# A change to a kernel

A Trainium2 kernel in Tile for eight cores. Each change is traced through the code before it is run; then its result is given, and at the end why.

## The inputs

From the reference program:

~~~python
D_MODEL = 1024
BATCH = 1
SEQ = 1024
DEPTH = 1
EPS = 1e-6
NEG_INF = -1e30
Q_BLOCK = 128
MLA_HEADS = 8
MLA_NOPE = 64
MLA_ROPE = 32
MLA_V = 64
MLA_Q_RANK = 384
MLA_KV_RANK = 256
ROPE_THETA = 10000.0
NSA_HEADS = 8
NSA_KV_HEADS = 2
NSA_REP = NSA_HEADS // NSA_KV_HEADS
NSA_DH = 64
L_CMP = 32
D_CMP = 16
CMP_HID = 128
L_SEL = 64
N_SEL = 16
W_WIN = 512
D_MIX = MLA_HEADS * MLA_V + NSA_HEADS * NSA_DH
NSA_KV = NSA_KV_HEADS * NSA_DH
D_IN = MLA_Q_RANK + MLA_KV_RANK + MLA_ROPE + NSA_HEADS * NSA_DH + 6 * NSA_KV + 3 * NSA_HEADS
D_FF = 2816
CONV_W = 3
kernel_name = 'mla_nsa_hybrid_convffn'
_drawn_inputs = setup_float32
def setup_float32(seed: int = 0) -> dict:
    key = jax.random.key(0)
    ks = jax.random.split(key, 20)
    f32 = jnp.float32
    L = DEPTH
    def nrm(k, shape, fan_in):
        return jax.random.normal(k, shape, f32) * (fan_in ** -0.5)
    def gain(k, shape):
        return 1.0 + 0.01 * jax.random.normal(k, shape, f32)
    return {
        'x': jax.random.normal(ks[0], (BATCH, SEQ, D_MODEL), f32),
        'attn_norm': gain(ks[1], (L, D_MODEL)),
        'w_in': nrm(ks[2], (L, D_MODEL, D_IN), D_MODEL),
        'q_norm': gain(ks[3], (L, MLA_Q_RANK)),
        'kv_norm': gain(ks[4], (L, MLA_KV_RANK)),
        'w_uq': nrm(ks[5], (L, MLA_Q_RANK, MLA_HEADS * (MLA_NOPE + MLA_ROPE)), MLA_Q_RANK),
        'w_ukv': nrm(ks[6], (L, MLA_KV_RANK, MLA_HEADS * (MLA_NOPE + MLA_V)), MLA_KV_RANK),
        'cmp_pos_k': 0.1 * jax.random.normal(ks[7], (L, L_CMP, NSA_DH), f32),
        'cmp_pos_v': 0.1 * jax.random.normal(ks[8], (L, L_CMP, NSA_DH), f32),
        'cmp_k_w1': nrm(ks[9], (L, L_CMP, NSA_DH, CMP_HID), L_CMP * NSA_DH),
        'cmp_k_w2': nrm(ks[10], (L, CMP_HID, NSA_DH), CMP_HID),
        'cmp_v_w1': nrm(ks[11], (L, L_CMP, NSA_DH, CMP_HID), L_CMP * NSA_DH),
        'cmp_v_w2': nrm(ks[12], (L, CMP_HID, NSA_DH), CMP_HID),
        'w_o': nrm(ks[13], (L, D_MIX, D_MODEL), D_MIX),
        'ffn_norm': gain(ks[14], (L, D_MODEL)),
        'w_up': nrm(ks[15], (L, D_MODEL, 2 * D_FF), D_MODEL),
        'conv_w': nrm(ks[16], (L, CONV_W, 2 * D_FF), CONV_W),
        'conv_b': 0.01 * jax.random.normal(ks[17], (L, 2 * D_FF), f32),
        'w_down': nrm(ks[18], (L, D_FF, D_MODEL), D_FF),
        'final_norm': gain(ks[19], (D_MODEL,)),
    }
def setup_float32(seed=0):
    import zlib
    import numpy as np
    out = dict(_drawn_inputs(seed))
    spreads = {}
    factors = {'attn_norm': 8.0,
     'q_norm': 8.0,
     'kv_norm': 8.0,
     'cmp_pos_k': 8.0,
     'ffn_norm': 32.247,
     'conv_b': 32.195,
     'final_norm': 32.258,
     'cmp_pos_v': 8.0}
    for name, (base, spread) in spreads.items():
        noise = np.random.default_rng([zlib.crc32(name.encode()), seed]).standard_normal(out[name].shape)
        drawn = base * np.exp(spread * noise) if base else spread * noise
        out[name] = jnp.asarray(drawn.astype(out[name].dtype))
    for name, factor in factors.items():
        out[name] = (out[name] * factor).astype(out[name].dtype)
    return out
def setup_inputs():
    return {k: jnp.asarray(v).astype(jnp.bfloat16) for k, v in setup_float32(0).items()}
~~~

## The kernel

This version passes the check below. Parts that the changes do not touch are left out, as marked.

~~~python
from contextlib import ExitStack
import numpy as np
import ml_dtypes
import concourse.bass as bass
from concourse import mybir
BF = mybir.dt.bfloat16
F32 = mybir.dt.float32
F16 = mybir.dt.float16
AX = mybir.AxisListType
OP = mybir.AluOpType
AF = mybir.ActivationFunctionType
bf16 = ml_dtypes.bfloat16
MS = 256.0
S = 1024
D = 1024
NT = 8
DIN = 1976
H = 8
NCMP = 63
EPS = 1e-6
NEG = -1e30
NFF = 22
NA = 14
G8 = [list(range(8))]
C_CQ, C_CKV, C_KR, C_QN = 0, 384, 640, 672
C_KC, C_VC, C_KS, C_VS, C_KW, C_VW, C_GT = 1184, 1312, 1440, 1568, 1696, 1824, 1952
def input_shard_spec():
    return {}
def _tables():
# ... lines 30 to 45 left out
    cc = np.tile(np.concatenate([c, c], 0), (4, 1))
    ss = np.tile(np.concatenate([-s, s], 0), (4, 1))
    t["rope"] = np.concatenate(
        [cc.reshape(128, 8, 128).transpose(1, 0, 2), ss.reshape(128, 8, 128).transpose(1, 0, 2)],
        axis=2,
# ... lines 51 to 77 left out
def kernel(tc, ins, outs):
    nc = tc.nc
    ET = mybir.EngineType
    with tc.manual_schedule(engines={ET.PE, ET.Activation, ET.DVE, ET.SP}):
        _body(tc, nc, ins, outs)
def _body(tc, nc, ins, outs):
# ... lines 84 to 89 left out
    w_up = ins["w_up"][0].rearrange("(k p) c -> p k c", p=128)
    w_dn = ins["w_down"][0].rearrange("(k p) c -> p k c", p=128)
    w_o = ins["w_o"][0]
    pid = nc.sync.partition_id()
    V, SC, GP = nc.vector, nc.scalar, nc.gpsimd
    sd, ad = nc.sync.dma_start, nc.scalar.dma_start
    def mm(o, l, r, start, stop):
        nc.tensor.matmul(o, l, r, start=start, stop=stop, skip_group_check=True)
    def act(o, i, f, **kw):
        SC.activation(o, i, f, **kw)
    def row(a):
        return ins[a][0].rearrange("(a b) -> a b", b=128)
    with ExitStack() as es:
        P = es.enter_context(tc.tile_pool(name="P", bufs=1))
        gA = P.tile([128, 112], F32, name="gA")
# ... lines 105 to 109 left out
        cst = P.tile([128, 128 * 5 + 504 + 8], BF, name="cst")
# ... lines 111 to 113 left out
        id16 = P.tile([128, 128], F16, name="id16")
        x_sb = P.tile([128, D], BF, name="x_sb")
        xh = P.tile([2, D], BF, name="xh")
        selh = P.tile([2, 2], BF, name="selh")
        gB = P.tile([128, 88], F32, name="gB")
        gfin = P.tile([128, D], BF, name="gfin")
        WO = P.tile([128, 8, D], BF, name="WO")
        WUa = P.tile([128, 8, 2, NA * 128], BF, name="WUa")
        R3 = P.tile([128, 8, 130], BF, name="R3")
        S3 = P.tile([128, 8, 130], BF, name="S3")
        As = ExitStack()
        A = As.enter_context(tc.tile_pool(name="A", bufs=1, side="right"))
        R1 = A.tile([128, 8, 322], F16, name="R1")
        R2a = A.tile([128, 8, 384], F16, name="R2a")
        R2b = A.tile([128, 8, 264], BF, name="R2b")
        W1 = A.tile([128, 32, 128], BF, name="W1")
        w2k = A.tile([128, 64], BF, name="w2k")
        w2v = A.tile([128, 64], BF, name="w2v")
        posT = A.tile([128, 32], BF, name="posT")
        kcmp = A.tile([128, 64], F16, name="kcmp")
        vcmp = A.tile([64, 66], BF, name="vcmp")
        O = A.tile([128, 8, 128], BF, name="O")
        hb = A.tile([128, 2], F32, name="hb")
        AW = As.enter_context(tc.tile_pool(name="AW", bufs=2, side="right"))
        P1s = ExitStack()
        P1 = P1s.enter_context(tc.tile_pool(name="P1", bufs=1))
        WI = P1.tile([128, 8, DIN], BF, name="WI")
        WQ = P1.tile([128, 3, 768], BF, name="WQ")
        WQN = P1.tile([128, 3, 8, 64], BF, name="WQN")
        WQR = P1.tile([128, 3, 8, 32], BF, name="WQR")
        WKN = P1.tile([128, 2, 8, 64], BF, name="WKN")
        WQS = P1.tile([128, 3, 8, 32], BF, name="WQS")
        WKRS = P1.tile([128, 8, 32], BF, name="WKRS")
        WKV = P1.tile([128, 2, 1024], BF, name="WKV")
        S1 = P1.tile([128, 8, 322], F16, name="S1")
        S2a = P1.tile([64, 8, 384], F16, name="S2a")
        S2b = P1.tile([128, 8, 264], BF, name="S2b")
        rope = P1.tile([128, 256], F32, name="rope")
        graw1 = P1.tile([128, 128], BF, name="graw1")
        graw2 = P1.tile([128, 128], BF, name="graw2")
        praw = P1.tile([32, 2, 64], BF, name="praw")
        xn = P1.tile([128, D], F16, name="xn")
        nT = P1.tile([128, 8, 128], F16, name="nT")
        wz = P1.tile([128, 512], BF, name="wz")
        V.memset(wz[:], 0.0)
        sd(out=x_sb[:], in_=x[bass.ds(pid * 128, 128), :])
# ... lines 160 to 163 left out
        sd(out=cst[:, 0:256], in_=tb["cst"][:, 0:256])
        sd(out=graw1[16:19], in_=row("q_norm"))
        sd(out=graw1[19:21], in_=row("kv_norm"))
        sd(out=rope[:], in_=tb["rope"][bass.ds(pid, 1), :, :].rearrange("a p c -> (a p) c"))
        sd(out=WQ[:], in_=w_uq)
        sd(out=WKV[:], in_=w_ukv)
        sd(out=graw1[8:16], in_=row("ffn_norm"))
        sd(out=graw1[21:65], in_=row("conv_b"))
        cw = ins["conv_w"][0].rearrange("w (a b) -> w a b", b=128)
        sd(out=graw1[65:109], in_=cw[2])
        sd(out=graw2[0:44], in_=cw[0])
        sd(out=graw2[44:88], in_=cw[1])
# ... lines 176 to 182 left out
        sd(out=cst[:, 256:], in_=tb["cst"][:, 256:])
        sd(out=R2a[64:69, :, 0:128], in_=tb["qaug"][bass.ds(pid, 1), :, :].rearrange("a r (s f) -> (a r) s f", f=128))
        sd(out=R2a[64:69, :, 128:256], in_=tb["kaug"][:, :].rearrange("r (s f) -> r s f", f=128))
        sd(out=R2a[64:69, :, 256:384], in_=tb["kaugw"][:, :].rearrange("r (s f) -> r s f", f=128))
        sd(out=kcmp[64:69, :], in_=tb["caug"][:, :])
        sd(out=w2k[:], in_=ins["cmp_k_w2"][0])
        sd(out=w2v[:], in_=ins["cmp_v_w2"][0])
        sd(out=praw[:, 0, :], in_=ins["cmp_pos_k"][0])
        sd(out=praw[:, 1, :], in_=ins["cmp_pos_v"][0])
        s0 = (pid * 128 + 1022) % 1024
        sd(out=xh[:], in_=x[bass.ds(s0, 2), :])
        sd(out=selh[:], in_=tb["selh"][bass.ds(pid, 1), :, :].rearrange("a p c -> (a p) c"))
        PS1s = ExitStack()
        PS = PS1s.enter_context(tc.psum_pool(name="PS", bufs=1))
        PB = PS1s.enter_context(tc.psum_pool(name="PB", bufs=5))
        def warm(n):
            pw = PB.tile([128, 512], F32, name="pw", tag="pw", bufs=1)
            for _ in range(n):
                mm(pw[:], wz[:, 0:128], wz[:], True, True)
        warm(8)
        junk = S1[:].rearrange("p a b -> p (a b)")[:, 0:D]
        ssx = P1.tile([128, 1], F32, name="ssx")
        rsx = P1.tile([128, 1], F32, name="rsx")
        pg0 = PB.tile([128, 8], F32, name="pg0", tag="b")
        mm(pg0[:], graw1[0:8, :], id16[0:8, 0:8], True, True)
        V.tensor_copy(gA[:, 0:8], pg0[:])
        act(junk, x_sb[:], AF.Square, accum_out=ssx[:])
        act(rsx[:], ssx[:], AF.Ln, scale=1.0 / D, bias=epst)
        act(rsx[:], rsx[:], AF.Exp, scale=-0.5)
        warm(4)
        for a in range(2):
            V.tensor_scalar(xn[:, a * 512 : a * 512 + 512], x_sb[:, a * 512 : a * 512 + 512], rsx[:], None, OP.mult)
        kr3 = WI[:, :, 640:672].rearrange("p k (a b) -> p k a b", a=2)
        ws3 = WKRS[:].rearrange("p k (a b) -> p k a b", a=2)
        ptx = [PB.tile([128, 4, 128], F16, name="ptx%d" % a, tag="b") for a in range(2)]
        for k in range(8):
            nc.tensor.transpose(ptx[k // 4][:, k % 4, :], xn[:, k * 128 : k * 128 + 128], id16[:])
        V.tensor_tensor(nT[:, 0:4, :], ptx[0][:], gA[:, 0:4].unsqueeze(2).to_broadcast([128, 4, 128]), OP.mult)
        for k in range(4, 8):
            act(nT[:, k, :], ptx[1][:, k - 4, :], AF.Copy, scale=gA[:, k : k + 1])
        GP.tensor_copy(ws3[:, :, 0, :], kr3[:, :, 1, :])
        GP.tensor_copy(ws3[:, :, 1, :], kr3[:, :, 0, :])
        GP.memset(S1[96:128, :, 0:128], 0.0)
        GP.memset(S1[96:128, :, 128:256], MS)
        GP.memset(S1[:, :, 320:322], 1.0)
        z1 = PS.tile([128, 8, 128], F32, name="z1", tag="a")
        for c in range(5):
            for k in range(8):
                mm(z1[:, c, :], WI[:, k, c * 128 : c * 128 + 128], nT[:, k, :], k == 0, k == 7)
        for k in range(8):
            mm(z1[0:32, 5, :], WI[:, k, 640:672], nT[:, k, :], k == 0, k == 7)
# ... lines 234 to 237 left out
        for k in range(3):
            V.tensor_copy(WQN[:, k, :, :], qr4[:, k, :, 0:64])
            GP.tensor_copy(WQR[:, k, :, :], qr4[:, k, :, 64:96])
            GP.tensor_copy(WQS[:, k, :, 0:16], qr4[:, k, :, 80:96])
            GP.tensor_copy(WQS[:, k, :, 16:32], qr4[:, k, :, 64:80])
        pg = PB.tile([128, 512], BF, name="pg", tag="b")
        nc.tensor.transpose(pg[:, 0:109], graw1[0:109, :], ident[0:109, 0:109])
        nc.tensor.transpose(pg[:, 128:216], graw2[0:88, :], ident[0:88, 0:88])
        sq = P1.tile([128, 5, 128], BF, name="sq")
        act(sq[:, 0:3, :], z1[:, 0:3, :], AF.Square, scale=384.0 ** -0.5)
        act(sq[:, 3:5, :], z1[:, 3:5, :], AF.Square, scale=256.0 ** -0.5)
        V.tensor_copy(gA[:, 8:109], pg[:, 8:109])
        pr = PB.tile([128, 2, 128], F32, name="pr", tag="b")
        for c in range(3):
            mm(pr[:, 0, :], ones, sq[:, c, :], c == 0, c == 2)
        for c in range(2):
            mm(pr[:, 1, :], ones, sq[:, 3 + c, :], c == 0, c == 1)
        rq = P1.tile([128, 2, 128], F32, name="rq")
        act(rq[:], pr[:], AF.Ln, bias=epst)
        act(rq[:], rq[:], AF.Exp, scale=-0.5)
        t1 = P1.tile([128, 2, 128], F32, name="t1")
        cosb, sinb = rope[:, 0:128], rope[:, 128:256]
        krb = P1.tile([32, 1, 128], F16, name="krb")
# ... lines 261 to 266 left out
        cn = P1.tile([128, 5, 128], F16, name="cn")
        for c in range(5):
            V.scalar_tensor_tensor(cn[:, c, :], z1[:, c, :], gA[:, 16 + c : 17 + c], rq[:, c // 3, :], OP.mult, OP.mult)
        pqr = PB.tile([128, 4, 128], F32, name="pqr", tag="b")
        for t in range(2):
            for k in range(3):
                mm(pqr[:, t, :], WQR[:, k, 4 * t : 4 * t + 4, :].rearrange("p a b -> p (a b)"), cn[:, k, :], k == 0, k == 2)
            for k in range(3):
                mm(pqr[:, 2 + t, :], WQS[:, k, 4 * t : 4 * t + 4, :].rearrange("p a b -> p (a b)"), cn[:, k, :], k == 0, k == 2)
        pq = PB.tile([128, 4, 128], F32, name="pq", tag="b")
        for t in range(4):
            for k in range(3):
                mm(pq[:, t, :], WQN[:, k, 2 * t : 2 * t + 2, :].rearrange("p a b -> p (a b)"), cn[:, k, :], k == 0, k == 2)
        pk = PB.tile([128, 4, 128], F32, name="pk", tag="b")
        for t in range(4):
            for k in range(2):
                mm(pk[:, t, :], WKN[:, k, 2 * t : 2 * t + 2, :].rearrange("p a b -> p (a b)"), cn[:, 3 + k, :], k == 0, k == 1)
        pv = PB.tile([128, 8, 64], F32, name="pv", tag="b")
        for k in range(2):
            mm(pv[:], cn[:, 3 + k, :], kv4[:, k, :, 64:128], k == 0, k == 1)
        t2 = P1.tile([128, 4, 128], F32, name="t2")
        V.tensor_tensor(t2[:, 0:2, :], pqr[:, 0:2, :], cosb.unsqueeze(1).to_broadcast([128, 2, 128]), OP.mult)
        V.tensor_tensor(t2[:, 2:4, :], pqr[:, 2:4, :], sinb.unsqueeze(1).to_broadcast([128, 2, 128]), OP.mult)
        S1r = S1[64:96, :, 0:128].rearrange("p (t e) f -> p t e f", e=4)
# ... lines 291 to 294 left out
        for j in range(4):
            eng = GP if j < 2 else V
            eng.tensor_tensor(S1r[:, :, j, :], t2[32 * j : 32 * j + 32, 0:2, :], t2[32 * j : 32 * j + 32, 2:4, :], OP.add)
        SC.copy(S1k[:, :, 0, :], pk[0:64])
        V.tensor_copy(S1k[:, :, 1, :], pk[64:128])
        SC.copy(S1[:, :, 256:320], pv[:])
        with tc.collective(replica_groups=G8, shared_outs=[R1[:]], sems=1) as cc:
            inc = cc.remote_dma_broadcast_einops(R1[:], S1[:], remote_sem=cc.sems[0], rearrange="R p S f -> S p R f")
            cc.wait_inc(cc.sems[0], inc, acquire=[R1[:]])
        V.tensor_copy(W1[0:1, 0, 0:1], S1[0:1, 7, 319:320])
        V.tensor_copy(W1[64:65, 0, 0:1], S1[0:1, 7, 319:320])
        sd(out=W1[0:64], in_=ins["cmp_k_w1"][0].rearrange("l d e -> d l e"))
        sd(out=W1[64:128], in_=ins["cmp_v_w1"][0].rearrange("l d e -> d l e"))
        GP.memset(S2b[:, :, 192:193], 1.0)
        GP.memset(S2b[:, :, 257:258], 1.0)
        GP.memset(S2b[:, :, 261:264], 0.0)
        nq = PB.tile([128, 4, 128], F32, name="nq", tag="b")
        for t in range(4):
            for k in range(8):
                mm(nq[:, t, :], WI[:, k, C_QN + t * 128 : C_QN + t * 128 + 128], nT[:, k, :], k == 0, k == 7)
        S2q = S2a[:, :, 0:128].rearrange("p (t e) f -> p t e f", e=2)
        nk = PB.tile([128, 4, 128], F32, name="nk", tag="b")
        for i, c in enumerate((C_KC, C_VC, C_KS, C_KW)):
            for k in range(8):
                mm(nk[:, i, :], WI[:, k, c : c + 128], nT[:, k, :], k == 0, k == 7)
        nv = PB.tile([128, 512], F32, name="nv", tag="b")
        for k in range(8):
            mm(nv[:, 0:128], nT[:, k, :], WI[:, k, C_VS : C_VS + 128], k == 0, k == 7)
        for k in range(8):
            mm(nv[:, 128:280], nT[:, k, :], WI[:, k, C_VW : C_VW + 152], k == 0, k == 7)
        SC.copy(S2q[:, :, 0, :], nq[0:64])
        V.tensor_copy(S2q[:, :, 1, :], nq[64:128])
        V.tensor_copy(gB[:], pg[:, 128:216])
        cp = [SC.copy, V.tensor_copy]
        for g in range(2):
            r = slice(64 * g, 64 * g + 64)
            cp[g](S2b[0:64, 4 * g, 0:128], nk[r, 0, :])
            cp[g](S2b[64:128, 4 * g, 0:128], nk[r, 1, :])
        for g in range(2):
            r = slice(64 * g, 64 * g + 64)
            cp[g](S2a[:, 4 * g, 128:384].rearrange("p (a b) -> p a b", a=2), nk[r, 2:4, :])
            V.tensor_copy(
                S2a[:, 4 * g + 1 : 4 * g + 4, 128:384], S2a[:, 4 * g : 4 * g + 1, 128:384].to_broadcast([64, 3, 256])
            )
        for g in range(2):
# ... lines 340 to 343 left out
            V.tensor_copy(
                S2b[:, 4 * g + 1 : 4 * g + 4, 0:258], S2b[:, 4 * g : 4 * g + 1, 0:258].to_broadcast([128, 3, 258])
            )
        SC.copy(S2b[:, :, 258:261], nv[:, 256:280].rearrange("p (h c) -> p h c", c=3))
        with tc.collective(replica_groups=G8, shared_outs=[R2a[:], R2b[:]], sems=1) as cc:
            inc = cc.remote_dma_broadcast_einops(R2a[0:64], S2a[:], remote_sem=cc.sems[0], rearrange="R p S f -> S p R f")
            inc += cc.remote_dma_broadcast_einops(R2b[:], S2b[:], remote_sem=cc.sems[0], rearrange="R p S f -> S p R f")
            cc.wait_inc(cc.sems[0], inc, acquire=[R2a[:], R2b[:]])
        V.tensor_copy(WO[0:1, 0, 0:1], S2b[0:1, 0, 258:259])
        V.tensor_copy(WO[64:65, 0, 0:1], S2b[64:65, 0, 258:259])
        sd(out=WO[0:64], in_=w_o[0:512, :].rearrange("(h p) c -> p h c", p=64))
        sd(out=WO[64:128], in_=w_o[512:1024, :].rearrange("(h p) c -> p h c", p=64))
        sd(out=gfin[:], in_=ins["final_norm"][:].unsqueeze(0).to_broadcast([128, D]))
        pgp = PB.tile([128, 32], BF, name="pgp", tag="b")
        nc.tensor.transpose(pgp[:], praw[:].rearrange("p a b -> p (a b)"), ident[0:32, 0:32])
        V.tensor_copy(posT[:], pgp[:])
        PS1s.close()
        P1s.close()
        PD = es.enter_context(tc.tile_pool(name="PD", bufs=1, reuse_waits="tile"))
        WD = PD.tile([128, NFF, D], BF, name="WD")
        WUb = PD.tile([128, 8, 2, (NFF - NA) * 128], BF, name="WUb")
        def up_piece(c, b, gate=None):
            t, base = (WUa, 0) if c < NA else (WUb, NA)
            o = b * 2816 + c * 128
            dst = t[:, :, b, (c - base) * 128 : (c - base + 2) * 128]
            if gate is not None:
                GP.tensor_copy(dst[0:1, 0, 0:1], gate)
            sd(out=dst, in_=w_up[:, :, o : o + 256])
        def dn_piece(c, n, gate=None):
            if gate is not None:
                GP.tensor_copy(WD[0:1, c, 0:1], gate)
            sd(out=WD[:, c : c + n, :], in_=w_dn[:, c : c + n, :])
        pieces = []
        for c in range(0, 10, 2):
            pieces += [lambda g, c=c: up_piece(c, 0, g), lambda g, c=c: up_piece(c, 1, g)]
        PAs = ExitStack()
        PX = PAs.enter_context(tc.psum_pool(name="PX", bufs=2))
        PY = PAs.enter_context(tc.psum_pool(name="PY", bufs=2))
        PZ = PAs.enter_context(tc.psum_pool(name="PZ", bufs=2))
        gat = A.tile([128, 8, 3], F32, name="gat")
        osum = A.tile([128, 8, 64], F32, name="osum")
        class Br:
            pass
        def mk(tag, q, k, v, mrow, scale, win, norm):
            b = Br()
            b.q, b.k, b.v, b.mrow, b.scale, b.win, b.norm = q, k, v, mrow, scale, win, norm
            b.nm = A.tile([128, 8], BF, name="nm" + tag)
            return b
        def p1_step(b, qt):
            lo = max(0, qt - 4) if b.win else 0
            ps = PX.tile([128, 1024], F32, name="ps", tag="ps")
            for c0 in range(lo, qt + 1, 4):
                c1 = min(c0 + 4, qt + 1)
                o0, o1 = (c0 - lo) * 128, (c1 - lo) * 128
                last = c1 == qt + 1
                lowm = b.win and qt >= 4 and c0 == lo
                mm(ps[:, o0:o1], b.q(qt, qt + 1), b.k(c0, c1), True, not (last or lowm))
                if lowm:
                    mm(ps[:, 0:128], ident, maskw, False, not last)
                if last:
                    mm(ps[:, o1 - 128 : o1], ident, mask1, False, True)
            n = (qt + 1 - lo) * 128
            V.tensor_reduce(b.nm[:, qt : qt + 1], ps[:, 0:n], axis=AX.X, op=OP.max)
            return 0.07 + n / 960.0
        def pm_step(b, g):
            pm = PY.tile([128, 512], F32, name="pm", tag="st")
            for qt in range(4 * g, 4 * g + 4):
                mm(pm[0:1, (qt % 4) * 128 : (qt % 4) * 128 + 128], b.nm[:, qt : qt + 1], nident, True, True)
            SC.copy(b.mrow(g), pm[0:1, :].rearrange("p (a f) -> p a f", a=4))
            return 0.55
        pend = []
        def flush(n):
            while len(pend) > n:
                pend.pop(0)()
        def p2_step(b, g, kt):
            if kt == 0:
                b.acc = PZ.tile([128, 4, 65], F32, name="acc", tag="acc")
            q0 = max(kt, 4 * g)
            q1 = min(kt + 5, 4 * g + 4) if b.win else 4 * g + 4
            st = PY.tile([128, 512], F32, name="st", tag="st")
            n = (q1 - q0) * 128
            diag = kt >= 4 * g
            wlow = b.win and 4 * g <= kt + 4 < 4 * g + 4
            mm(st[:, 0:n], b.k(kt, kt + 1), b.q(q0, q1), True, not (diag or wlow))
            if diag:
                mm(st[:, 0:128], mask1, ident, False, not wlow)
            if wlow:
                mm(st[:, n - 128 : n], maskw, ident, False, True)
            pt = AW.tile([128, 512], BF, name="pt", tag="pt", bufs=4)
            act(pt[:, 0:n], st[:, 0:n], AF.Exp, scale=b.scale)
            acc = b.acc
            def pv():
                for qt in range(q0, q1):
                    mm(acc[:, qt % 4, :], pt[:, (qt - q0) * 128 : (qt - q0) * 128 + 128], b.v(kt),
                       kt == 0 and qt == q0, kt == qt)
                if kt == 4 * g + 3:
                    b.norm(acc, g)
            pend.append(pv)
            flush(2)
            return 0.1 + n / 1200.0
        def bc(r):
            return r.unsqueeze(2).to_broadcast([128, 4, 64])
        def norm_mla(acc, g):
            rec = AW.tile([128, 4], F32, name="rec", tag="rec")
            V.reciprocal(rec[:], acc[:, :, 64])
            V.tensor_tensor(O[:, 4 * g : 4 * g + 4, 0:64], acc[:, :, 0:64], bc(rec[:]), OP.mult)
        def norm_nsa(gi, final):
            def f(acc, g):
                gs = slice(4 * g, 4 * g + 4)
                rec = AW.tile([128, 4], F32, name="rec", tag="rec")
                V.reciprocal(rec[:], acc[:, :, 64])
                V.tensor_tensor(rec[:], rec[:], gat[:, gs, gi], OP.mult)
                if final:
                    for qt in range(4 * g, 4 * g + 4):
                        V.scalar_tensor_tensor(
                            O[:, qt, 64:128], acc[:, qt % 4, 0:64], rec[:, qt % 4 : qt % 4 + 1], osum[:, qt, :],
                            OP.mult, OP.add,
                        )
                    transposes(g)
                else:
                    tmp = AW.tile([128, 4, 64], F32, name="tmp", tag="tmp")
                    V.tensor_tensor(tmp[:], acc[:, :, 0:64], bc(rec[:]), OP.mult)
                    GP.tensor_tensor(osum[:, gs, :], tmp[:], osum[:, gs, :], OP.add)
            return f
        def transposes(g):
            po = PY.tile([128, 4, 128], BF, name="po", tag="st")
            for qt in range(4):
                nc.tensor.transpose(po[:, qt, :], O[:, 4 * g + qt, :], ident)
            V.tensor_copy(S3[:, 4 * g : 4 * g + 2, 2:130], po[:, 0:2, :])
            SC.copy(S3[:, 4 * g + 2 : 4 * g + 4, 2:130], po[:, 2:4, :])
            n = 4 if g == 0 else 3
            V.tensor_copy(S3[:, 4 * g + 1 : 4 * g + 1 + n, 0:2], po[:, 0:n, 126:128])
        GP.memset(S3[:, 0:1, 0:2], 0.0)
        def comp_a():
            ph = PX.tile([128, 1024], F32, name="ph", tag="ps")
            for l in range(32):
                mm(ph[:, 66:67], W1[0:64, l, :], posT[0:64, l : l + 1], l == 0, l == 31)
                mm(ph[:, 578:579], W1[64:128, l, :], posT[64:128, l : l + 1], l == 0, l == 31)
            V.tensor_copy(hb[:], ph[:].rearrange("p (a b) -> p a b", a=2)[:, :, 66])
            ph = PX.tile([128, 1024], F32, name="ph", tag="ps")
            kcv = R2b[:, :, 0:128].rearrange("p s (n l) -> p s n l", l=16)
            for l in range(32):
                for b in range(2):
                    o = 512 * b + (1 if l < 16 else 0)
                    r = slice(64 * b, 64 * b + 64)
                    mm(ph[:, o : o + 64], W1[r, l, :], kcv[r, :, :, l % 16], l == 0, l == 31)
            hu = A.tile([128, 2, 63], F32, name="hu")
            for b in range(2):
                V.tensor_scalar(hu[:, b, :], ph[:, 512 * b + 1 : 512 * b + 64], hb[:, b : b + 1], None, OP.add)
            ha = A.tile([128, 2, 63], F32, name="ha")
            GP.tensor_tensor(ha[:], hu[:], hu[:], OP.mult)
            GP.tensor_scalar(ha[:], ha[:], 0.044715, 1.0, OP.mult, OP.add)
            GP.tensor_tensor(ha[:], ha[:], hu[:], OP.mult)
            GP.tensor_scalar(ha[:], ha[:], -26.0, None, OP.max)
            GP.tensor_scalar(gat[:], R2b[:, :, 258:261], -42.0, None, OP.max)
            comp_a.h = (hu, ha)
            return 0.5
        def comp_b():
            hu, ha = comp_a.h
            act(gat[:], gat[:], AF.Exp, scale=-1.0)
            act(gat[:], gat[:], AF.Ln, bias=onef)
            act(gat[:], gat[:], AF.Exp, scale=-1.0)
            act(ha[:], ha[:], AF.Exp, scale=-2.0 * float(np.sqrt(2.0 / np.pi)))
            act(ha[:], ha[:], AF.Ln, bias=onef)
            act(ha[:], ha[:], AF.Exp, scale=-1.0)
            hg = A.tile([128, 2, 63], BF, name="hg")
            GP.tensor_tensor(hg[:], ha[:], hu[:], OP.mult)
            comp_a.hg = hg
            return 1.0
        def comp_c():
            hg = comp_a.hg
            pc = PY.tile([128, 512], F32, name="pc", tag="st")
            mm(pc[0:64, 0:63], w2k[:], hg[:, 0, :], True, True)
            mm(pc[0:63, 128:192], hg[:, 1, :], w2v[:], True, True)
            V.tensor_copy(kcmp[0:64, 0:63], pc[0:64, 0:63])
            GP.memset(vcmp[:, 64:66], 1.0)
            V.tensor_copy(vcmp[0:63, 0:64], pc[0:63, 128:192])
            return 0.3
        def comp_d():
            psc = PX.tile([128, 1024], F32, name="psc", tag="ps")
# ... lines 524 to 526 left out
            cm = A.tile([128, 8], F32, name="cm")
            cpr = A.tile([128, 8, 63], BF, name="cpr")
# ... lines 529 to 534 left out
        def comp_e():
            cpr = comp_a.cpr
            ptc = PY.tile([64, 8, 128], BF, name="ptc", tag="st")
            for qt in range(8):
                nc.tensor.transpose(ptc[0:63, qt, :], cpr[:, qt, :], ident)
            pcT = A.tile([64, 8, 128], BF, name="pcT")
            SC.copy(pcT[0:63], ptc[0:63])
            comp_a.pcT = pcT
            return 1.0
        def comp_f():
            pcT = comp_a.pcT
            for g in range(2):
                gs = slice(4 * g, 4 * g + 4)
                acc = PZ.tile([128, 4, 65], F32, name="accc", tag="acc")
                for qt in range(4 * g, 4 * g + 4):
                    mm(acc[:, qt % 4, :], pcT[0:63, qt, :], vcmp[0:63, 0:65], True, True)
                rec = AW.tile([128, 4], F32, name="rec", tag="rec")
                V.reciprocal(rec[:], acc[:, :, 64])
                V.tensor_tensor(rec[:], rec[:], gat[:, gs, 0], OP.mult)
                V.tensor_tensor(rec[:], rec[:], valid[:, gs], OP.mult)
                V.tensor_tensor(osum[:, gs, :], acc[:, :, 0:64], bc(rec[:]), OP.mult)
            return 0.0
        bm = mk("m", lambda a, b: R1[0:97, a:b, 0:128], lambda a, b: R1[0:97, a:b, 128:256],
                lambda k: R1[:, k, 256:321], lambda g: R1[96:97, 4 * g : 4 * g + 4, 0:128],
                96.0 ** -0.5, False, norm_mla)
        bs = mk("s", lambda a, b: R2a[0:69, a:b, 0:128], lambda a, b: R2a[0:69, a:b, 128:256],
                lambda k: R2b[:, k, 128:193], lambda g: R2a[64:65, 4 * g : 4 * g + 4, 0:128],
                0.125, False, norm_nsa(1, False))
        bw = mk("w", lambda a, b: R2a[0:97, a:b, 0:128], lambda a, b: R2a[0:97, a:b, 256:384],
                lambda k: R2b[:, k, 193:258], lambda g: R2a[96:97, 4 * g : 4 * g + 4, 0:128],
                0.125, True, norm_nsa(2, True))
        s1 = []
        for bi, b in enumerate((bm, bs, bw)):
            for qt in range(8):
# ... lines 569 to 571 left out
                if qt == 4:
                    s1.append(("pm", b, 0))
        s1.append(("pm", bw, 1))
        s2 = []
        for b in (bm, bs, bw):
            for g in range(2):
                s2 += [("p2", b, g, kt) for kt in range(4 * g + 4)]
            if b is bm:
                s2 += [("f", f) for f in (comp_a, comp_b, comp_c, comp_d, comp_e)]
        i = next(i for i, u in enumerate(s2) if u[0] == "p2" and u[1] is bs)
        s2.insert(i + 2, ("f", comp_f))
        done = set()
        t1_, t2_ = 0.0, 0.0
        npc = 0
        while s1 or s2:
            nxt = s2[0] if s2 else None
            ready = nxt is not None and (nxt[0] != "p2" or (id(nxt[1]), nxt[2]) in done)
            if s1 and (not ready or t1_ <= t2_):
                u = s1.pop(0)
                if u[0] == "p1":
                    t1_ += p1_step(u[1], u[2])
                    if pieces and u[2] >= 3:
                        pieces.pop(0)(u[1].nm[0:1, u[2] : u[2] + 1])
                else:
                    t2_ = max(t2_, t1_) + pm_step(u[1], u[2])
                    done.add((id(u[1]), u[2]))
            else:
                s2.pop(0)
                t2_ += nxt[1]() if nxt[0] == "f" else p2_step(*nxt[1:])
        flush(0)
        for p in pieces:
            p(bw.nm[0:1, 7:8])
        with tc.collective(replica_groups=G8, shared_outs=[R3[:]], sems=1) as cc:
            inc = cc.remote_dma_broadcast_einops(R3[:], S3[:], remote_sem=cc.sems[0], rearrange="R p S f -> S p R f")
            cc.wait_inc(cc.sems[0], inc, acquire=[R3[:]])
        for c in range(10, NFF, 2):
            gate = S3[0:1, 7, 129:130] if c == 10 else None
            up_piece(c, 0, gate)
            up_piece(c, 1)
            if c == 10:
# ... lines 612 to 617 left out
        dn = PD2.tile([128, 2, 512], F32, name="dn")
        F = es.enter_context(tc.tile_pool(name="F", bufs=1, side="right"))
        FW = es.enter_context(tc.tile_pool(name="FW", bufs=3, side="right"))
        PU = es.enter_context(tc.psum_pool(name="PU", bufs=3))
        hn = F.tile([128, 8, 130], BF, name="hn")
        h16 = F.tile([128, 8, 128], F16, name="h16")
        hsq = F.tile([128, 9, 130], BF, name="hsq")
        rs = F.tile([128, 1, 130], F32, name="rs")
        PH = es.enter_context(tc.psum_pool(name="PH", bufs=1))
        hT = [PH.tile([128, 512], F32, name="hT%d" % b) for b in range(3)]
        def hv(m, a=0, b=130):
            return hT[m // 3][:, (m % 3) * 130 + a : (m % 3) * 130 + b]
# ... lines 630 to 645 left out
        def up(j):
            pu = PU.tile([128, 2, 130], F32, name="pu", tag="pu")
            wu, jw = (WUa, j) if j < NA else (WUb, j - NA)
            for b in range(2):
                for k in range(8):
                    mm(pu[:, b, :], wu[:, k, b, jw * 128 : jw * 128 + 128], hn[:, k, :], k == 0, k == 7)
            return pu
        def conv(j, pu):
            us = FW.tile([128, 2, 130], F32, name="us", tag="us")
            V.tensor_tensor(us[:], pu[:], rs[:].to_broadcast([128, 2, 130]), OP.mult)
            cv = FW.tile([128, 2, 128], F32, name="cv", tag="cv")
# ... lines 657 to 663 left out
            sg = FW.tile([128, 128], F32, name="sg", tag="sg")
            act(sg[:], cv[:, 0, :], AF.Silu)
            at = FW.tile([128, 128], BF, name="at", tag="at", bufs=4)
            GP.tensor_tensor(at[:], sg[:], cv[:, 1, :], OP.mult)
            return at
        def down(j, at):
            for n in range(2):
                mm(dn[:, n, :], at[:], WD[:, j, n * 512 : n * 512 + 512], False, j == NFF - 1)
        LAG = 2
        ats = {}
        for j in range(NFF):
            pu = up(j)
            if j == 0:
                prs = PU.tile([128, 130], F32, name="prs", tag="pu")
# ... lines 678 to 688 left out
        of = F.tile([128, D], BF, name="of")
        jk = F.tile([128, 2, 512], BF, name="jk")
        fs = F.tile([128, 4], F32, name="fs")
# ... lines 692 to 695 left out
        G = F.tile([128, 8, D], BF, name="G")
# ... lines 697 to 699 left out
        sd(out=out.rearrange("(r p) f -> p r f", p=128), in_=G[:])
~~~

## The check

Each version is built for the chip and then run in the instruction-level simulator with its race detector on. The run must end, and the outputs must be finite and agree with the reference within bounds. A version can fail by a data race, a semaphore race, a deadlock, NaN or inf, wrong values, a read of memory that it has not written, or a refusal by the build. The simulator fills memory that was never written with NaN and refuses most reads of bytes that still belong to an earlier tile. Tile gives a tile its slot at its first write; tiles of one tag take their slots in the order in which the code first writes them, while other ready work may be reordered; a deadlock over slots is found when the kernel is built.

## Change 1, to the kernel above

~~~diff
--- before.py
+++ after.py
@@ -97,6 +97,13 @@
         nc.tensor.matmul(o, l, r, start=start, stop=stop, skip_group_check=True)
     def act(o, i, f, **kw):
         SC.activation(o, i, f, **kw)
+    def after(d, r):
+        tc.add_manual_dep(
+            d.ins, r.ins.name,
+            mybir.DependencyInfo(mybir.DependencyClass.Sync, mybir.DependencyReason.DATA),
+            reason="load paced by compute",
+        )
+        return d
     def row(a):
         return ins[a][0].rearrange("(a b) -> a b", b=128)
     with ExitStack() as es:
@@ -192,18 +199,19 @@
         s0 = (pid * 128 + 1022) % 1024
         sd(out=xh[:], in_=x[bass.ds(s0, 2), :])
         sd(out=selh[:], in_=tb["selh"][bass.ds(pid, 1), :, :].rearrange("a p c -> (a p) c"))
-        PS1s = ExitStack()
-        PS = PS1s.enter_context(tc.psum_pool(name="PS", bufs=1))
-        PB = PS1s.enter_context(tc.psum_pool(name="PB", bufs=5))
+        PAs = ExitStack()
+        PX = PAs.enter_context(tc.psum_pool(name="PX", bufs=2))
+        PY = PAs.enter_context(tc.psum_pool(name="PY", bufs=2))
+        PZ = PAs.enter_context(tc.psum_pool(name="PZ", bufs=2))
         def warm(n):
-            pw = PB.tile([128, 512], F32, name="pw", tag="pw", bufs=1)
+            pw = PZ.tile([128, 512], F32, name="pw", tag="acc")
             for _ in range(n):
                 mm(pw[:], wz[:, 0:128], wz[:], True, True)
         warm(8)
         junk = S1[:].rearrange("p a b -> p (a b)")[:, 0:D]
         ssx = P1.tile([128, 1], F32, name="ssx")
         rsx = P1.tile([128, 1], F32, name="rsx")
-        pg0 = PB.tile([128, 8], F32, name="pg0", tag="b")
+        pg0 = PZ.tile([128, 8], F32, name="pg0", tag="acc")
         mm(pg0[:], graw1[0:8, :], id16[0:8, 0:8], True, True)
         V.tensor_copy(gA[:, 0:8], pg0[:])
         act(junk, x_sb[:], AF.Square, accum_out=ssx[:])
@@ -214,7 +222,7 @@
             V.tensor_scalar(xn[:, a * 512 : a * 512 + 512], x_sb[:, a * 512 : a * 512 + 512], rsx[:], None, OP.mult)
         kr3 = WI[:, :, 640:672].rearrange("p k (a b) -> p k a b", a=2)
         ws3 = WKRS[:].rearrange("p k (a b) -> p k a b", a=2)
-        ptx = [PB.tile([128, 4, 128], F16, name="ptx%d" % a, tag="b") for a in range(2)]
+        ptx = [PY.tile([128, 4, 128], F16, name="ptx%d" % a, tag="st") for a in range(2)]
         for k in range(8):
             nc.tensor.transpose(ptx[k // 4][:, k % 4, :], xn[:, k * 128 : k * 128 + 128], id16[:])
         V.tensor_tensor(nT[:, 0:4, :], ptx[0][:], gA[:, 0:4].unsqueeze(2).to_broadcast([128, 4, 128]), OP.mult)
@@ -225,7 +233,7 @@
         GP.memset(S1[96:128, :, 0:128], 0.0)
         GP.memset(S1[96:128, :, 128:256], MS)
         GP.memset(S1[:, :, 320:322], 1.0)
-        z1 = PS.tile([128, 8, 128], F32, name="z1", tag="a")
+        z1 = PX.tile([128, 8, 128], F32, name="z1", tag="ps")
         for c in range(5):
             for k in range(8):
                 mm(z1[:, c, :], WI[:, k, c * 128 : c * 128 + 128], nT[:, k, :], k == 0, k == 7)
@@ -240,14 +248,14 @@
             GP.tensor_copy(WQR[:, k, :, :], qr4[:, k, :, 64:96])
             GP.tensor_copy(WQS[:, k, :, 0:16], qr4[:, k, :, 80:96])
             GP.tensor_copy(WQS[:, k, :, 16:32], qr4[:, k, :, 64:80])
-        pg = PB.tile([128, 512], BF, name="pg", tag="b")
+        pg = PZ.tile([128, 512], BF, name="pg", tag="acc")
         nc.tensor.transpose(pg[:, 0:109], graw1[0:109, :], ident[0:109, 0:109])
         nc.tensor.transpose(pg[:, 128:216], graw2[0:88, :], ident[0:88, 0:88])
         sq = P1.tile([128, 5, 128], BF, name="sq")
         act(sq[:, 0:3, :], z1[:, 0:3, :], AF.Square, scale=384.0 ** -0.5)
         act(sq[:, 3:5, :], z1[:, 3:5, :], AF.Square, scale=256.0 ** -0.5)
         V.tensor_copy(gA[:, 8:109], pg[:, 8:109])
-        pr = PB.tile([128, 2, 128], F32, name="pr", tag="b")
+        pr = PZ.tile([128, 2, 128], F32, name="pr", tag="acc")
         for c in range(3):
             mm(pr[:, 0, :], ones, sq[:, c, :], c == 0, c == 2)
         for c in range(2):
@@ -267,21 +275,21 @@
         cn = P1.tile([128, 5, 128], F16, name="cn")
         for c in range(5):
             V.scalar_tensor_tensor(cn[:, c, :], z1[:, c, :], gA[:, 16 + c : 17 + c], rq[:, c // 3, :], OP.mult, OP.mult)
-        pqr = PB.tile([128, 4, 128], F32, name="pqr", tag="b")
+        pqq = PX.tile([128, 2, 4, 128], F32, name="pqq", tag="ps")
+        pqr, pq = pqq[:, 0], pqq[:, 1]
         for t in range(2):
             for k in range(3):
                 mm(pqr[:, t, :], WQR[:, k, 4 * t : 4 * t + 4, :].rearrange("p a b -> p (a b)"), cn[:, k, :], k == 0, k == 2)
             for k in range(3):
                 mm(pqr[:, 2 + t, :], WQS[:, k, 4 * t : 4 * t + 4, :].rearrange("p a b -> p (a b)"), cn[:, k, :], k == 0, k == 2)
-        pq = PB.tile([128, 4, 128], F32, name="pq", tag="b")
         for t in range(4):
             for k in range(3):
                 mm(pq[:, t, :], WQN[:, k, 2 * t : 2 * t + 2, :].rearrange("p a b -> p (a b)"), cn[:, k, :], k == 0, k == 2)
-        pk = PB.tile([128, 4, 128], F32, name="pk", tag="b")
+        pk = PY.tile([128, 4, 128], F32, name="pk", tag="st")
         for t in range(4):
             for k in range(2):
                 mm(pk[:, t, :], WKN[:, k, 2 * t : 2 * t + 2, :].rearrange("p a b -> p (a b)"), cn[:, 3 + k, :], k == 0, k == 1)
-        pv = PB.tile([128, 8, 64], F32, name="pv", tag="b")
+        pv = PY.tile([128, 8, 64], F32, name="pv", tag="st")
         for k in range(2):
             mm(pv[:], cn[:, 3 + k, :], kv4[:, k, :, 64:128], k == 0, k == 1)
         t2 = P1.tile([128, 4, 128], F32, name="t2")
@@ -297,27 +305,25 @@
             eng.tensor_tensor(S1r[:, :, j, :], t2[32 * j : 32 * j + 32, 0:2, :], t2[32 * j : 32 * j + 32, 2:4, :], OP.add)
         SC.copy(S1k[:, :, 0, :], pk[0:64])
         V.tensor_copy(S1k[:, :, 1, :], pk[64:128])
-        SC.copy(S1[:, :, 256:320], pv[:])
+        s1done = SC.copy(S1[:, :, 256:320], pv[:])
         with tc.collective(replica_groups=G8, shared_outs=[R1[:]], sems=1) as cc:
             inc = cc.remote_dma_broadcast_einops(R1[:], S1[:], remote_sem=cc.sems[0], rearrange="R p S f -> S p R f")
             cc.wait_inc(cc.sems[0], inc, acquire=[R1[:]])
-        V.tensor_copy(W1[0:1, 0, 0:1], S1[0:1, 7, 319:320])
-        V.tensor_copy(W1[64:65, 0, 0:1], S1[0:1, 7, 319:320])
-        sd(out=W1[0:64], in_=ins["cmp_k_w1"][0].rearrange("l d e -> d l e"))
+        after(sd(out=W1[0:64], in_=ins["cmp_k_w1"][0].rearrange("l d e -> d l e")), s1done)
         sd(out=W1[64:128], in_=ins["cmp_v_w1"][0].rearrange("l d e -> d l e"))
         GP.memset(S2b[:, :, 192:193], 1.0)
         GP.memset(S2b[:, :, 257:258], 1.0)
         GP.memset(S2b[:, :, 261:264], 0.0)
-        nq = PB.tile([128, 4, 128], F32, name="nq", tag="b")
+        nqk = PX.tile([128, 2, 4, 128], F32, name="nqk", tag="ps")
+        nq, nk = nqk[:, 0], nqk[:, 1]
         for t in range(4):
             for k in range(8):
                 mm(nq[:, t, :], WI[:, k, C_QN + t * 128 : C_QN + t * 128 + 128], nT[:, k, :], k == 0, k == 7)
         S2q = S2a[:, :, 0:128].rearrange("p (t e) f -> p t e f", e=2)
-        nk = PB.tile([128, 4, 128], F32, name="nk", tag="b")
         for i, c in enumerate((C_KC, C_VC, C_KS, C_KW)):
             for k in range(8):
                 mm(nk[:, i, :], WI[:, k, c : c + 128], nT[:, k, :], k == 0, k == 7)
-        nv = PB.tile([128, 512], F32, name="nv", tag="b")
+        nv = PZ.tile([128, 512], F32, name="nv", tag="acc")
         for k in range(8):
             mm(nv[:, 0:128], nT[:, k, :], WI[:, k, C_VS : C_VS + 128], k == 0, k == 7)
         for k in range(8):
@@ -333,7 +339,7 @@
         for g in range(2):
             r = slice(64 * g, 64 * g + 64)
             cp[g](S2a[:, 4 * g, 128:384].rearrange("p (a b) -> p a b", a=2), nk[r, 2:4, :])
-            V.tensor_copy(
+            GP.tensor_copy(
                 S2a[:, 4 * g + 1 : 4 * g + 4, 128:384], S2a[:, 4 * g : 4 * g + 1, 128:384].to_broadcast([64, 3, 256])
             )
         for g in range(2):
@@ -344,20 +350,17 @@
             V.tensor_copy(
                 S2b[:, 4 * g + 1 : 4 * g + 4, 0:258], S2b[:, 4 * g : 4 * g + 1, 0:258].to_broadcast([128, 3, 258])
             )
-        SC.copy(S2b[:, :, 258:261], nv[:, 256:280].rearrange("p (h c) -> p h c", c=3))
+        s2done = SC.copy(S2b[:, :, 258:261], nv[:, 256:280].rearrange("p (h c) -> p h c", c=3))
         with tc.collective(replica_groups=G8, shared_outs=[R2a[:], R2b[:]], sems=1) as cc:
             inc = cc.remote_dma_broadcast_einops(R2a[0:64], S2a[:], remote_sem=cc.sems[0], rearrange="R p S f -> S p R f")
             inc += cc.remote_dma_broadcast_einops(R2b[:], S2b[:], remote_sem=cc.sems[0], rearrange="R p S f -> S p R f")
             cc.wait_inc(cc.sems[0], inc, acquire=[R2a[:], R2b[:]])
-        V.tensor_copy(WO[0:1, 0, 0:1], S2b[0:1, 0, 258:259])
-        V.tensor_copy(WO[64:65, 0, 0:1], S2b[64:65, 0, 258:259])
-        sd(out=WO[0:64], in_=w_o[0:512, :].rearrange("(h p) c -> p h c", p=64))
+        after(sd(out=WO[0:64], in_=w_o[0:512, :].rearrange("(h p) c -> p h c", p=64)), s2done)
         sd(out=WO[64:128], in_=w_o[512:1024, :].rearrange("(h p) c -> p h c", p=64))
         sd(out=gfin[:], in_=ins["final_norm"][:].unsqueeze(0).to_broadcast([128, D]))
-        pgp = PB.tile([128, 32], BF, name="pgp", tag="b")
+        pgp = PZ.tile([128, 32], BF, name="pgp", tag="acc")
         nc.tensor.transpose(pgp[:], praw[:].rearrange("p a b -> p (a b)"), ident[0:32, 0:32])
         V.tensor_copy(posT[:], pgp[:])
-        PS1s.close()
         P1s.close()
         PD = es.enter_context(tc.tile_pool(name="PD", bufs=1, reuse_waits="tile"))
         WD = PD.tile([128, NFF, D], BF, name="WD")
@@ -366,20 +369,14 @@
             t, base = (WUa, 0) if c < NA else (WUb, NA)
             o = b * 2816 + c * 128
             dst = t[:, :, b, (c - base) * 128 : (c - base + 2) * 128]
+            d = sd(out=dst, in_=w_up[:, :, o : o + 256])
             if gate is not None:
-                GP.tensor_copy(dst[0:1, 0, 0:1], gate)
-            sd(out=dst, in_=w_up[:, :, o : o + 256])
-        def dn_piece(c, n, gate=None):
-            if gate is not None:
-                GP.tensor_copy(WD[0:1, c, 0:1], gate)
+                after(d, gate)
+        def dn_piece(c, n):
             sd(out=WD[:, c : c + n, :], in_=w_dn[:, c : c + n, :])
         pieces = []
         for c in range(0, 10, 2):
             pieces += [lambda g, c=c: up_piece(c, 0, g), lambda g, c=c: up_piece(c, 1, g)]
-        PAs = ExitStack()
-        PX = PAs.enter_context(tc.psum_pool(name="PX", bufs=2))
-        PY = PAs.enter_context(tc.psum_pool(name="PY", bufs=2))
-        PZ = PAs.enter_context(tc.psum_pool(name="PZ", bufs=2))
         gat = A.tile([128, 8, 3], F32, name="gat")
         osum = A.tile([128, 8, 64], F32, name="osum")
         class Br:
@@ -403,7 +400,7 @@
                 if last:
                     mm(ps[:, o1 - 128 : o1], ident, mask1, False, True)
             n = (qt + 1 - lo) * 128
-            V.tensor_reduce(b.nm[:, qt : qt + 1], ps[:, 0:n], axis=AX.X, op=OP.max)
+            b.red = V.tensor_reduce(b.nm[:, qt : qt + 1], ps[:, 0:n], axis=AX.X, op=OP.max)
             return 0.07 + n / 960.0
         def pm_step(b, g):
             pm = PY.tile([128, 512], F32, name="pm", tag="st")
@@ -461,10 +458,9 @@
                         )
                     transposes(g)
                 else:
-                    tmp = AW.tile([128, 4, 64], F32, name="tmp", tag="tmp")
-                    V.tensor_tensor(tmp[:], acc[:, :, 0:64], bc(rec[:]), OP.mult)
-                    GP.tensor_tensor(osum[:, gs, :], tmp[:], osum[:, gs, :], OP.add)
+                    V.tensor_tensor(osum[:, gs, :], acc[:, :, 0:64], bc(rec[:]), OP.mult)
             return f
+        s3ops = [None]
         def transposes(g):
             po = PY.tile([128, 4, 128], BF, name="po", tag="st")
             for qt in range(4):
@@ -472,14 +468,16 @@
             V.tensor_copy(S3[:, 4 * g : 4 * g + 2, 2:130], po[:, 0:2, :])
             SC.copy(S3[:, 4 * g + 2 : 4 * g + 4, 2:130], po[:, 2:4, :])
             n = 4 if g == 0 else 3
-            V.tensor_copy(S3[:, 4 * g + 1 : 4 * g + 1 + n, 0:2], po[:, 0:n, 126:128])
+            s3ops[0] = V.tensor_copy(S3[:, 4 * g + 1 : 4 * g + 1 + n, 0:2], po[:, 0:n, 126:128])
         GP.memset(S3[:, 0:1, 0:2], 0.0)
-        def comp_a():
+        def comp_0():
             ph = PX.tile([128, 1024], F32, name="ph", tag="ps")
             for l in range(32):
                 mm(ph[:, 66:67], W1[0:64, l, :], posT[0:64, l : l + 1], l == 0, l == 31)
                 mm(ph[:, 578:579], W1[64:128, l, :], posT[64:128, l : l + 1], l == 0, l == 31)
             V.tensor_copy(hb[:], ph[:].rearrange("p (a b) -> p a b", a=2)[:, :, 66])
+            return 0.0
+        def comp_a():
             ph = PX.tile([128, 1024], F32, name="ph", tag="ps")
             kcv = R2b[:, :, 0:128].rearrange("p s (n l) -> p s n l", l=16)
             for l in range(32):
@@ -495,21 +493,22 @@
             GP.tensor_scalar(ha[:], ha[:], 0.044715, 1.0, OP.mult, OP.add)
             GP.tensor_tensor(ha[:], ha[:], hu[:], OP.mult)
             GP.tensor_scalar(ha[:], ha[:], -26.0, None, OP.max)
-            GP.tensor_scalar(gat[:], R2b[:, :, 258:261], -42.0, None, OP.max)
             comp_a.h = (hu, ha)
-            return 0.5
-        def comp_b():
-            hu, ha = comp_a.h
+            return 0.0
+        def gates():
             act(gat[:], gat[:], AF.Exp, scale=-1.0)
             act(gat[:], gat[:], AF.Ln, bias=onef)
             act(gat[:], gat[:], AF.Exp, scale=-1.0)
+            return 0.4
+        def comp_b():
+            hu, ha = comp_a.h
             act(ha[:], ha[:], AF.Exp, scale=-2.0 * float(np.sqrt(2.0 / np.pi)))
             act(ha[:], ha[:], AF.Ln, bias=onef)
             act(ha[:], ha[:], AF.Exp, scale=-1.0)
             hg = A.tile([128, 2, 63], BF, name="hg")
             GP.tensor_tensor(hg[:], ha[:], hu[:], OP.mult)
             comp_a.hg = hg
-            return 1.0
+            return 0.6
         def comp_c():
             hg = comp_a.hg
             pc = PY.tile([128, 512], F32, name="pc", tag="st")
@@ -552,15 +551,17 @@
                 V.reciprocal(rec[:], acc[:, :, 64])
                 V.tensor_tensor(rec[:], rec[:], gat[:, gs, 0], OP.mult)
                 V.tensor_tensor(rec[:], rec[:], valid[:, gs], OP.mult)
-                V.tensor_tensor(osum[:, gs, :], acc[:, :, 0:64], bc(rec[:]), OP.mult)
+                tmp = AW.tile([128, 4, 64], F32, name="tmp", tag="tmp")
+                V.tensor_tensor(tmp[:], acc[:, :, 0:64], bc(rec[:]), OP.mult)
+                GP.tensor_tensor(osum[:, gs, :], tmp[:], osum[:, gs, :], OP.add)
             return 0.0
-        bm = mk("m", lambda a, b: R1[0:97, a:b, 0:128], lambda a, b: R1[0:97, a:b, 128:256],
+        bm = mk("m", lambda a, b: R1[:, a:b, 0:128], lambda a, b: R1[:, a:b, 128:256],
                 lambda k: R1[:, k, 256:321], lambda g: R1[96:97, 4 * g : 4 * g + 4, 0:128],
                 96.0 ** -0.5, False, norm_mla)
-        bs = mk("s", lambda a, b: R2a[0:69, a:b, 0:128], lambda a, b: R2a[0:69, a:b, 128:256],
+        bs = mk("s", lambda a, b: R2a[:, a:b, 0:128], lambda a, b: R2a[:, a:b, 128:256],
                 lambda k: R2b[:, k, 128:193], lambda g: R2a[64:65, 4 * g : 4 * g + 4, 0:128],
                 0.125, False, norm_nsa(1, False))
-        bw = mk("w", lambda a, b: R2a[0:97, a:b, 0:128], lambda a, b: R2a[0:97, a:b, 256:384],
+        bw = mk("w", lambda a, b: R2a[:, a:b, 0:128], lambda a, b: R2a[:, a:b, 256:384],
                 lambda k: R2b[:, k, 193:258], lambda g: R2a[96:97, 4 * g : 4 * g + 4, 0:128],
                 0.125, True, norm_nsa(2, True))
         s1 = []
@@ -573,13 +574,16 @@
                     s1.append(("pm", b, 0))
         s1.append(("pm", bw, 1))
         s2 = []
-        for b in (bm, bs, bw):
+        extra = {
+            ("m", 1, 3): [comp_0], ("m", 1, 7): [comp_a], ("s", 0, 0): [gates], ("s", 0, 2): [comp_b],
+            ("s", 0, 3): [comp_c], ("s", 1, 1): [comp_d], ("s", 1, 4): [comp_e], ("s", 1, 7): [comp_f],
+        }
+        for b, t in ((bm, "m"), (bs, "s"), (bw, "w")):
             for g in range(2):
-                s2 += [("p2", b, g, kt) for kt in range(4 * g + 4)]
-            if b is bm:
-                s2 += [("f", f) for f in (comp_a, comp_b, comp_c, comp_d, comp_e)]
-        i = next(i for i, u in enumerate(s2) if u[0] == "p2" and u[1] is bs)
-        s2.insert(i + 2, ("f", comp_f))
+                for kt in range(4 * g + 4):
+                    s2.append(("p2", b, g, kt))
+                    s2 += [("f", f) for f in extra.get((t, g, kt), ())]
+        GP.tensor_scalar(gat[:], R2b[:, :, 258:261], -42.0, None, OP.max)
         done = set()
         t1_, t2_ = 0.0, 0.0
         npc = 0
@@ -591,7 +595,7 @@
                 if u[0] == "p1":
                     t1_ += p1_step(u[1], u[2])
                     if pieces and u[2] >= 3:
-                        pieces.pop(0)(u[1].nm[0:1, u[2] : u[2] + 1])
+                        pieces.pop(0)(u[1].red)
                 else:
                     t2_ = max(t2_, t1_) + pm_step(u[1], u[2])
                     done.add((id(u[1]), u[2]))
@@ -599,13 +603,14 @@
                 s2.pop(0)
                 t2_ += nxt[1]() if nxt[0] == "f" else p2_step(*nxt[1:])
         flush(0)
+        s3done = s3ops[0]
         for p in pieces:
-            p(bw.nm[0:1, 7:8])
+            p(bw.red)
         with tc.collective(replica_groups=G8, shared_outs=[R3[:]], sems=1) as cc:
             inc = cc.remote_dma_broadcast_einops(R3[:], S3[:], remote_sem=cc.sems[0], rearrange="R p S f -> S p R f")
             cc.wait_inc(cc.sems[0], inc, acquire=[R3[:]])
         for c in range(10, NFF, 2):
-            gate = S3[0:1, 7, 129:130] if c == 10 else None
+            gate = s3done if c == 10 else None
             up_piece(c, 0, gate)
             up_piece(c, 1)
             if c == 10:
~~~

### Trace

1. The diff, hunk by hunk.
- `after(d, r)` is added: it records a Sync edge between two instructions.
- Pools `PS`/`PB` go. `PX`, `PY`, `PZ` (2 bufs each) open early; `pw` and `pg0` go to `PZ` tag "acc".
- `ptx` goes to `PY` "st", `z1` to `PX` "ps", `pg` and `pr` to `PZ`.
- `pqr` and `pq` become halves of `pqq` in `PX`; `pk` and `pv` go to `PY`.
- The `W1` gate copies go; the first `W1` load is tied to `s1done`. `nq` and `nk` become halves of `nqk` in `PX`; `nv` goes to `PZ`.
- One `S2a` replication moves from `V` to `GP`.
- The `WO` gates become an edge on `s2done`; `pgp` goes to `PZ`; `PS1s.close()` goes.
- `up_piece` and `dn_piece` lose their gate copies; the late pool openings go.
- `b.red` keeps the reduce instruction.
- `norm_nsa` non-final now writes `osum` instead of adding to it. `s3ops` holds the last `S3` copy.
- `comp_a` is split into `comp_0` and `comp_a`; `comp_b` into `gates` and `comp_b`; the `gat` clamp moves.
- `comp_f` now adds a `tmp` into `osum`.
- Score operands widen to all 128 partitions of `R1` and `R2a`.
- The `s2` order is built from `extra`; late gates become `bw.red` and `s3done`.

2. PSUM space. `PX` holds 1024 fp32 per partition, 4 KiB, so 2 banks times 2 slots is 4. `PY` has 2 slots of 2 KiB, 2 banks. `PZ` is set by `pw` and `nv` at 2 KiB, 2 banks. The sum is 8, exactly the eight banks the Trainium skill's PSUM page gives. `pqq[:, 0]` and `pqq[:, 1]` are 512 fp32 each, so each half is one bank and no matmul crosses a bank.

3. Can the "acc" tag lock up? First writes run `pw`, `pg0`, `pw`, `pg`, `pr`, `nv`, `pgp`, then the accumulators. `pg` is read late, by `V.tensor_copy(gB[:], pg[:, 128:216])`, which stands after the `nv` matmuls. If `nv` takes `pr`'s slot, that was freed by `act(rq[:], pr[:], AF.Ln, bias=epst)`. If it takes `pg`'s, it waits for the `gB` copy; ahead of that copy on DVE stands the `nq` copy, whose matmuls precede `nv` on PE. Nothing there needs `nv`. No cycle under either choice.

4. The "ps" and "st" tags. `z1`, `pqq`, `nqk`, then the first `ps`: `nqk` needs `z1` free, and its last printed reader is the `cn` loop, before `pqq`'s matmuls. `ptx0`, `ptx1`, `pk`, `pv`: the `ptx` readers are the two `nT` groups, long before `pk`. These move on.

5. The edges. `s1done`, `s2done`, `b.red` and `s3done` are each produced by earlier code than the load they pace. The loads still carry their tracked data dependencies, so removing the gates alters pacing only. `s3ops[0]` is set by `transposes(1)` before `flush(0)` returns, so it is not `None` when read.

6. Wider operands. `S1[96:128]` is filled with 0.0 in the query columns and `MS` in the key columns, and all 128 partitions are broadcast into `R1`. Rows 97 to 127 therefore add 0 times 256, which is zero. For `R2a`, rows 64 to 68 are loaded and row 96 of the queries is written by `pm_step`. The initial fill of rows 69 to 127 is not among the printed lines, so whether row 96 of the selection keys is zero cannot be settled here.

7. The GpSimd moves. The `S2a` replication, the `gat` clamp and the `comp_f` add touch only SBUF, so the rule that GpSimd has no PSUM access holds. `gat` is clamped before the loop; `gates` runs after (s,0,0). The first use of `gat` in `norm_nsa(1)` for g = 0 is later, as the next step shows.

8. The order of `osum`. Its printed writers are now `V.tensor_tensor(osum[:, gs, :], acc[:, :, 0:64], bc(rec[:]), OP.mult)` in the selection norm, which starts the sum, and `GP.tensor_tensor(osum[:, gs, :], tmp[:], osum[:, gs, :], OP.add)` in `comp_f`, which adds. So the norm for each g must be emitted before `comp_f`. Is it? The norm is called inside `pv` when `kt == 4 * g + 3`, and `pv` is deferred: `pend.append(pv)` then `flush(2)`, which leaves two closures waiting.

9. Run `pend` by hand.
- After (s,0,3): {s0kt2, s0kt3}.
- After (s,1,0): {s0kt3, s1kt0}.
- After (s,1,1): `s0kt3` runs, so the norm for g = 0 writes `osum[:, 0:4]`; left {s1kt0, s1kt1}.
- After (s,1,4): {s1kt3, s1kt4}.
- After (s,1,7): {s1kt6, s1kt7}.

`extra` has `("s", 1, 7): [comp_f]`, appended directly behind that p2 unit. Between the two the loop can only take `s1` units, and neither `p1_step` nor `pm_step` calls `flush`. So `comp_f` is emitted with `s1kt7` still pending.

10. `comp_f` trip g = 0: `gs` is 0:4, `osum[:, 0:4]` holds the selection part, and the add is right. Trip g = 1: `gs` is 4:8. The GP add reads `osum[:, 4:8, :]`, whose only other printed writer is the norm of (s, g = 1), still unissued. No memset of `osum` is printed; the old code started it in `comp_f` by a plain write. `osum` is the only tile of its tag in `A`, so no earlier tile of its tag left data there. The bytes are unwritten.

11. Can reordering rescue it? The add precedes the norm in code, so the tracked dependency makes the norm's write wait for the add's read, never the other way. (w,0,0) then runs `s1kt6`, and (w,0,1) runs `s1kt7`, whose norm overwrites `osum[:, 4:8]` with the selection part alone. The compressed branch for query tiles 4 to 7 is lost: even ignoring the unwritten read, those rows would come out finite and wrong.

12. Slots around `comp_f`. The live `acc` of (s,1) holds one "acc" slot; `accc` for g = 0 takes the other and frees it after the `tmp` multiply, and g = 1 follows. `tmp` and `rec` have 2 buffers each. No lock forms before the bad read.

13. Weighing. The read of `osum[:, 4:8, :]` before any write happens on every schedule and is met first; the simulator would supply NaN there. The later loss of the compressed part is second, hidden behind it. The unseen `R2a` fill remains unproved and is not used. The forecast is a failure by reading memory never written.

Verdict before the run: it reads memory that it has not written, or goes out of bounds (chance of passing: 4 in 100).

### Result

The version read memory that it had not written, or went out of bounds.

~~~text
concourse.bass_interp.WorkerFailure: Worker process crashed during simulation: 1 (exit code 1), 2 (exit code 1), 3 (exit code 1), 4 (exit code 1), 5 (exit code 1), 6 (exit code 1), 7 (exit code 1), 8 (exit code 1)
Worker 1 raised RuntimeError: Attempt to read data for sbuf tensor osum_521 (id: 58) accessed memory that's uninitialized
(The other workers' errors are in this exception's `raised`, and on stderr.)
~~~

## Trying a fix

Step 10 found this: `osum_521 (id: 58)`, reported by worker 1, is the `osum` tile that the add in `comp_f` reads for g = 1. The repair must emit `comp_f` after `s1kt7` and before the first final norm; behind ("w", 0, 1) does both.

~~~diff
--- before.py
+++ after.py
@@ -577,5 +577,5 @@
         extra = {
             ("m", 1, 3): [comp_0], ("m", 1, 7): [comp_a], ("s", 0, 0): [gates], ("s", 0, 2): [comp_b],
-            ("s", 0, 3): [comp_c], ("s", 1, 1): [comp_d], ("s", 1, 4): [comp_e], ("s", 1, 7): [comp_f],
+            ("s", 0, 3): [comp_c], ("s", 1, 1): [comp_d], ("s", 1, 4): [comp_e], ("w", 0, 1): [comp_f],
         }
         for b, t in ((bm, "m"), (bs, "s"), (bw, "w")):
~~~

After (w,0,1) the pending closures are w0kt0 and w0kt1, so both selection norms have written `osum`; the first final norm comes only at (w,1,1). The window accumulator is first written after both `accc` tiles, so the two "acc" slots suffice. The remaining risk is a wrong value from the wider `R2a` operands, whose fill rests on left-out lines, or a fault that the crash hid in the later phases. Both look small. Chance of passing: 86 in 100.

The patched version passed the check.

The patch cures the fault: the patched version passed, with both selection norms emitted before `comp_f` adds. All that moved is `comp_f`, from (s,1,7) to (w,0,1), so its work no longer comes ahead of the first window units; the rest of the change stands. The doubt over the wider `R2a` operands rested on left-out lines, as the forecast said, and no wrong value showed. The patched version was not run on a chip.

## Why change 1 failed

The rule that decides the case is that a sum must be started by a write before anything adds into it; it comes from the check, and the order comes from the code. Before the change `comp_f` made that write itself, behind the second selection unit, ahead of both adding norms. A chip would be harmed too (not run): the late norm overwrites `osum[:, 4:8]`, so the compressed branch is lost there.

The trace in hindsight. Step 9 decided it: `comp_f` is emitted "with `s1kt7` still pending". Recounting the list gives the same contents at every point.

Step 13, "the simulator would supply NaN there", is not what happened: the run raised RuntimeError at the read. Step 7, "as the next step shows", points to step 8; the count that shows it is in step 9.

Step 6 rested on a left-out fill of `R2a`, said so, and was not used. The patched version keeps the widened reads and passes, which closes that doubt for the check only. The PSUM slot doubts of steps 3, 4 and 12 are closed by the failing version itself: it reached the simulator, and a deadlock over slots would have been found when it was built. The patched version, with `comp_f` in its new place, was built as well. The lost compressed part of step 11 is absent from it.

To carry over. When a change swaps which of two writers starts a running sum and which adds, find where the starting write is really emitted; if it sits in a deferred queue, count the entries still pending where the adder is placed.
